# A change to a kernel

A Trainium2 kernel in raw Bass for eight cores. Each change is traced through the code before it is run; then its result is given, and at the end why.

## The inputs

From the reference program:

~~~python
D_MODEL = 2048
BATCH = 2
SEQ = 4096
DEPTH = 4
PLE_DIM = 256
ATTN_WIDTH = D_MODEL // 2
POOL_WIDTH = D_MODEL - ATTN_WIDTH
HEAD_DIM = 64
N_HEADS = ATTN_WIDTH // HEAD_DIM
N_KV_HEADS = max(1, N_HEADS // 8)
KV_GROUP = N_HEADS // N_KV_HEADS
WINDOW = 128
BLOCK = WINDOW
POOL_WINDOWS = (2, 4, 8, 16)
N_POOL_GROUPS = len(POOL_WINDOWS)
POOL_GROUP_DIM = POOL_WIDTH // N_POOL_GROUPS
REL_BUCKETS = 32
REL_MAX_DIST = 128
LN_EPS = 1e-5
DEEPNORM_ALPHA = (2.0 * DEPTH) ** 0.25
DEEPNORM_BETA = (8.0 * DEPTH) ** -0.25
Q_COLS = N_HEADS * HEAD_DIM
KV_COLS = N_KV_HEADS * HEAD_DIM
SPLIT_SIZES = (Q_COLS, KV_COLS, KV_COLS, ATTN_WIDTH, POOL_WIDTH, POOL_WIDTH)
SPLIT_POINTS = tuple(int(c) for c in np.cumsum(SPLIT_SIZES)[:-1])
IN_COLS = int(sum(SPLIT_SIZES))
def setup_inputs(seed: int = 0) -> dict:
    key = jax.random.key(seed)
    ks = jax.random.split(key, 14)
    f32 = jnp.float32
    x = jax.random.normal(ks[0], (BATCH, SEQ, D_MODEL), f32)
    p = jax.random.normal(ks[1], (DEPTH, BATCH, SEQ, PLE_DIM), f32)
    w_in = jax.random.normal(ks[2], (DEPTH, D_MODEL, IN_COLS), f32) * D_MODEL ** -0.5
    b_in = jax.random.normal(ks[3], (DEPTH, IN_COLS), f32) * 0.02
    w_out = jax.random.normal(ks[4], (DEPTH, D_MODEL, D_MODEL), f32) * (D_MODEL ** -0.5 * DEEPNORM_BETA)
    attn_sinks = jax.random.normal(ks[5], (DEPTH, N_HEADS), f32) * 0.5
    rel_bias = jax.random.normal(ks[6], (REL_BUCKETS, N_HEADS), f32) * 0.1
    w_pool = jax.random.normal(ks[7], (DEPTH, N_POOL_GROUPS, POOL_GROUP_DIM, POOL_GROUP_DIM), f32) * POOL_GROUP_DIM ** -0.5
    pool_scale = 1.0 + 0.1 * jax.random.normal(ks[8], (DEPTH, POOL_WIDTH), f32)
    w_ple = jax.random.normal(ks[9], (DEPTH, PLE_DIM, D_MODEL), f32) * PLE_DIM ** -0.5
    w_gate_ple = jax.random.normal(ks[10], (DEPTH, D_MODEL, D_MODEL), f32) * D_MODEL ** -0.5
    ln_gain = 1.0 + 0.02 * jax.random.normal(ks[11], (DEPTH, D_MODEL), f32)
    ln_bias = 0.02 * jax.random.normal(ks[12], (DEPTH, D_MODEL), f32)
    return {"x": x, "p": p, "w_in": w_in, "b_in": b_in, "w_out": w_out,
            "attn_sinks": attn_sinks, "rel_bias": rel_bias, "w_pool": w_pool,
            "pool_scale": pool_scale, "w_ple": w_ple, "w_gate_ple": w_gate_ple,
            "ln_gain": ln_gain, "ln_bias": ln_bias}
~~~

## The kernel

This version passes the check below. Parts that the changes do not touch are left out, as marked.

~~~python
import math
from contextlib import ExitStack
import numpy as np
import concourse.bass as bass
import concourse.mybir as mybir
from concourse.bass_utils import run_bass_kernel_spmd
F32 = mybir.dt.float32
BF16 = mybir.dt.bfloat16
U8 = mybir.dt.uint8
I32 = mybir.dt.int32
AF = mybir.ActivationFunctionType
ALU = mybir.AluOpType
AX = mybir.AxisListType
ESZ = {F32: 4, BF16: 2, U8: 1, I32: 4}
D = 2048
DC = 16
DEPTH = 4
B, S = 2, 4096
NCORES = 8
CHUNK = 1024
HALO = 512
T = CHUNK + HALO
NBLK = T // 128
KEEP = (NBLK - 1) * 128
ALPHA = (2.0 * DEPTH) ** 0.25
LN_EPS = 1e-5
SPLIT = 7
POOL_WINDOWS = (2, 4, 8, 16)
BIG = 1e30
NA = 34
CHUNK_AT = {"k": 0, "v": 1, "q": 2, "ga": 10, "u": 18, "gp": 26}
C_Q, C_K, C_GA, C_U, C_GP, C_PS, C_GAIN, C_BIAS, NCOL = 0, 8, 9, 17, 25, 33, 41, 57, 73
NSLOT = 5
ARENA_BYTES = 211456
class Arena:
    def __init__(self, tensor, size):
        self.t = tensor
        self.size = size
        self.top = 0
    def alloc(self, nbytes):
        off = (self.top + 31) // 32 * 32
        self.top = off + nbytes
        assert self.top <= self.size, ("SBUF arena overflow", self.top, self.size)
        return off
    def view(self, off, shape, dtype):
        n = int(np.prod(shape)) * ESZ[dtype]
        v = self.t[:, off:off + n].bitcast(dtype)
        if len(shape) == 1:
            return v
        names = "abcde"[:len(shape)]
        pat = "p (" + " ".join(names) + ") -> p " + " ".join(names)
        kw = {names[i]: shape[i] for i in range(len(shape) - 1)}
        return v.rearrange(pat, **kw)
    def new(self, shape, dtype):
        n = int(np.prod(shape)) * ESZ[dtype]
        off = self.alloc(n)
        return self.view(off, shape, dtype)
class Signal:
    def __init__(self, nc, stack, name, keys):
        self.sem = stack.enter_context(nc.semaphore(name))
        self.at = {k: i + 1 for i, k in enumerate(keys)}
        self.n = 0
    def __getitem__(self, key):
        return self.sem, self.at[key]
    def up(self, key):
        self.n += 1
        assert self.at[key] == self.n, key
        return self.sem, 1
class Landing:
    def __init__(self, nc, stack, name):
        self.sem = stack.enter_context(nc.semaphore(name))
        self.n = 0
    def up(self):
        self.n += 1
        return self.sem, 16
    def nth(self, n):
        return self.sem, 16 * n
class Slot:
    def __init__(self, kind, idx):
        self.kind, self.idx = kind, idx
        self.map = []
        self.score, self.turn, self.value = [], [], []
class Pass:
    def __init__(self, l, half):
        self.l, self.half = l, half
        self.b0, self.b1 = (l + 1, SPLIT) if half == "A" else (SPLIT, NBLK)
        self.nb = self.b1 - self.b0
        self.N = 128 * self.nb
        self.hal = 128 if half == "A" else 0
        self.wide = self.hal + self.N
        self.x0 = 128 * (self.b0 - 1)
        self.key0 = 0 if half == "A" else 1
        self.edge = 128 * (4 - self.b0) if half == "A" else None
        self.subs = [(j, i) for j in range(8) for i in range(self.nb)]
        seq = [("k", 0), ("v", 0), ("q", 0)]
        for j in range(8):
            a = "u" if j % 2 == 0 else "gp"
            ab = (j, j + 1) if j % 2 == 0 else (j - 1, j)
            seq += [(a, ab[0]), ("ga", j), ("g", 2 * j), (a, ab[1])]
            seq += [("q", j + 1)] if j < 7 else []
            seq += [("g", 2 * j + 1)]
        self.slots = [Slot(*k) for k in seq]
        last = len(seq) - 1
        for s in self.slots:
            if s.kind == "ga" and s.idx in (1, 3, 5):
                s.map.append(s.idx - 1)
            if s.kind == "q" and s.idx in (2, 4, 6):
                s.map.append(s.idx - 1)
        self.slots[-1].map = [6, 7]
        self.late = []
        lowest = [3 + max(6 * j - 1, 0) for j, _ in self.subs]
        latest = [last - 1] * len(self.subs)
        for n in reversed(range(len(self.subs) - 1)):
            latest[n] = max(latest[n + 1] - 1, lowest[n])
        at = 2
        for n, low in enumerate(lowest):
            at = min(max(at + 1, low, 3 + n * 45 // (len(self.subs) - 1)), latest[n])
            self.slots[at].score.append(n)
            self.slots[min(at + 2, last)].turn.append(n)
            (self.slots[at + 3].value if at + 3 <= last else self.late).append(n)
def pool_steps(p):
    return [2 + 2 * (pg + 2) + (2 if p.half == "A" else 0) - (0 if p.half == "A" else 1) for pg in range(4)]
def splits(n):
    return [(a, min(a + 512, n)) for a in range(0, n, 512)]
def build_program(n_layers):
    L = n_layers
    assert L == DEPTH
    nc = bass.Bass("TRN2", target_bir_lowering=False)
    def dram(name, shape, kind="ExternalInput"):
        return nc.dram_tensor(name, list(shape), F32, kind=kind).ap()
    xT_d = dram("xT", [DC, 128, T])
    pT_d = dram("pT", [L, 128, 2, T])
    wA_d = dram("wA", [L, NA, 128, 2048])
    wP_d = dram("wP", [L, 4, 128, 512])
    wG_d = dram("wG", [L, DC, 128, 2048])
    wO_d = dram("wO", [L, DC, 128, 2048])
    wE_d = dram("wE", [L, DC, 128, 256])
    cols_d = dram("cols", [128, L * NCOL])
    sink_d = dram("sink", [128, L * 16])
    vbias_d = dram("vbias", [128, L * 128])
    bias_d = dram("bias", [128, 16 * 256])
    mask_d = dram("mask", [128, 256])
    flag_d = dram("flag", [128, 8])
    invc_d = dram("invc", [128, 64])
    ident_d = dram("ident", [128, 128])
    out_d = dram("outT", [DC, 128, CHUNK], kind="ExternalOutput")
    stack = ExitStack()
    arena_t = stack.enter_context(nc.sbuf_tensor("arena", [128, ARENA_BYTES], U8))
    psum_t = stack.enter_context(nc.psum_tensor("psum", [128, 8, 512], F32))
    A = Arena(arena_t, ARENA_BYTES)
    x_off = A.alloc(DC * KEEP * 4)
    X = A.view(x_off, [DC, KEEP], F32)
    rxh = A.alloc(24576)
    rab = A.alloc(24576)
    ET = A.new([16, 256], BF16)
    KT = A.new([7 * 128], BF16)
    VT = A.new([7, 128], BF16)
    WS = A.new([NSLOT, 2048], BF16)
    Q_off = A.alloc(2 * 1280)
    SC = A.new([2, 2, 257], F32)
    PR = A.new([2, 2, 256], BF16)
    PTT = A.new([2, 2, 256], BF16)
# ... lines 163 to 166 left out
    WE = A.new([2, 256], BF16)
    WP = A.new([512], BF16)
    COLS = A.new([L, NCOL], F32)
    HALF = A.new([L, 24], F32)
    SINK = A.new([L, 8, 2], F32)
    VB = A.new([L, 128], F32)
    FLAG = A.new([8], F32)
    NEGF = A.new([1], F32)
    INVC = A.new([4, 16], F32)
    IDF = A.new([128], F32)
    IDENT = A.new([128], BF16)
    ONEF = A.new([128], F32)
    ONE = A.new([2], BF16)
    NEGM = A.new([2, 2], F32)
    SUM = A.new([2, 2], F32)
    REC = A.new([2, 2], F32)
    UC = A.new([8, 16], F32)
    ST = A.new([16], F32)
    VAR, TMP, RS, MR = (A.new([8], F32) for _ in range(4))
    def ring(s):
        return psum_t[:, 2 * s:2 * s + 2, :].rearrange("p a b -> p (a b)")
# ... lines 188 to 193 left out
    first, final = passes[0], passes[-1]
    no = {p: i for i, p in enumerate(passes)}
    def prev(p):
        return passes[no[p] - 1] if no[p] else None
    def xh(p, dc, a, b):
        if p is first:
            return A.view(x_off, [DC, KEEP * 2], BF16)[:, dc, KEEP * 2 - p.wide + a:KEEP * 2 - p.wide + b]
        return A.view(rxh, [DC, p.wide], BF16)[:, dc, a:b]
    def ab(p, j):
        return A.view(rab, [DC, p.N], BF16)[:, j, :]
    def big_tile(p, k):
        if p is first:
            return A.view(gt_off + k * 3072 if k < 4 else rxh, [768], F32)
        return A.view(gt_off + k * 2560, [p.N], F32)
    def gate_a(p, j):
        return big_tile(p, j % 2)
    def th_tile(p):
        return big_tile(p, 2)
    def gate_p(p, jb):
        return big_tile(p, 3 + jb % 2)
    def q_tile(p, j):
        if p is first:
            return A.view(rxh + 3072 + (j % 2) * 1536, [768], BF16)
        return A.view(Q_off + (j % 2) * 1280, [p.N], BF16)
    def u_tile(p):
        return A.view(rxh + 6144 if p is first else u_off, [16 + p.N], F32)
    def t_tile(p, k):
        if p is first:
            return A.view(rxh + 9312 + k * 1600, [400], F32)
        return A.view(t_off + k * 1344, [336], F32)
    def p_tile(p):
        return A.view(rxh + 12544 if p is first else pt_off, [2, p.N], BF16)
    def y_tile(p, k, dch):
        return A.view(gt_off + (k * 3072 if p is first else k * 2560), [2, p.N], BF16)[:, dch % 2, :]
    def diag_tile(q, k):
        return A.view(gt_off + 5120 + k * q.N * 4, [q.N], F32)
    def r_tile(q):
        return A.view(rab + 20480, [q.N], F32)
    def mr_tile(q):
        return A.view(gt_off + 5120, [q.N], F32)
    def diff_tile(p, j):
        return ab(p, 8 + (j + 2 if j < 6 else j))
    def edge_table(p):
        return A.view(rxh + 20480 if p is first else rab + 23552, [2, 256], BF16)
    def xrow(p, d):
        return X[:, d, p.x0:p.x0 + p.N]
# ... lines 240 to 254 left out
    through_no = {k: n for n, k in enumerate(through)}
    def bank(key):
        return ring(through_no[key] % 2) if key in through_no else spare_bank
    def sig(name, keys):
        return Signal(nc, stack, name, list(keys))
    of_subs = [(p, n) for p in passes for n in range(len(p.subs))]
    slots = [(p, s) for p in passes for s in p.slots]
# ... lines 262 to 268 left out
    def normed_at(d):
        return [] if d < 2 else [2 * d - 4, 2 * d - 3] if d < 4 else [d]
    chunk_mm = sig("chunk_mm", chunks)
    ple_mm = sig("ple_mm", rows)
    map_mm = sig("map_mm", [(p, jb) for p in passes for jb in range(8)])
# ... lines 274 to 289 left out
    init = sig("init", ["one", "onef", "ident", "half0", "half1", "half2", "sink", "negf"])
    table = sig("table", ["et"])
    v_out = sig("v_out", passes)
    carry = sig("carry", [(p, w) for p in passes if p.half == "A" for w in "kv"])
    ple_sum = sig("ple_sum", rows)
    th_done = sig("th_done", th_users)
# ... lines 296 to 308 left out
    table_in = Landing(nc, stack, "in_table")
    xh_in = {(p, k): Landing(nc, stack, "in_xh%d_%d" % (no[p], k)) for p in passes[:2] for k in range(8)}
    x_in = {(p, k): Landing(nc, stack, "in_x%d_%d" % (no[p], k)) for p in passes[:2] for k in range(4)}
    w_in = [Landing(nc, stack, "in_w%d" % k) for k in range(NSLOT)]
    we_in = [Landing(nc, stack, "in_we%d" % k) for k in range(2)]
# ... lines 314 to 316 left out
    NCONST = 6
    def last_sub(p):
        return p, len(p.subs) - 1
    def sub_before(p, n, k=1):
        i = sub_no[p, n] - k
        return of_subs[i] if i >= 0 else None
    def pe_program(pe):
        def free_bank(key):
            n = through_no[key]
            if n < 2:
                return
            p, kind, idx = through[n - 2]
            if kind == "k":
                pe.wait_ge(*k_out[p])
            elif kind == "v":
                pe.wait_ge(*v_out[p])
            elif kind == "q":
                pe.wait_ge(*q_out[p, idx])
            elif kind == "u":
                pe.wait_ge(*u_out[p, idx])
            elif kind in ("ga", "gp"):
                pe.wait_ge(*gate_in[p, kind, idx])
            elif kind == "g":
                pe.wait_ge(*th_out[p, kind, idx])
            elif kind == "e":
                pe.wait_ge(*ple_sum[p, idx])
            elif kind == "map":
                pe.wait_ge(*b_out[p, idx])
            elif kind == "o":
                pe.wait_ge(*y_out[p, idx])
            else:
                pe.wait_ge(*spread_out[p, kind])
        def weights(key):
            n = chunk_no[key]
            pe.wait_ge(*w_in[n % NSLOT].nth(n // NSLOT + 1))
            return WS[:, n % NSLOT, :].rearrange("p (a b) -> p a b", a=DC)
        def wide_chunk(p, key, a, b):
            free_bank(key)
            W = weights(key)
            out = bank(key)
            if key[1] == "k" and no[p] >= 2:
                pe.wait_ge(*xh_out[p, DC - 1])
            for dc in range(DC):
                if key[1] == "k" and no[p] < 2 and dc % 2 == 0:
                    pe.wait_ge(*xh_in[p, dc // 2].nth(1))
                for c, d in splits(b - a):
                    mm = pe.matmul(out[:, c:d], lhsT=W[:, dc, :], rhs=xh(p, dc, a + c, a + d), start=(dc == 0), stop=(dc == DC - 1))
            mm.then_inc(*chunk_mm.up(key))
        def v_chunk(p):
            key = (p, "v", 0)
            free_bank(key)
            W = weights(key)
            out = bank(key)
            for i in range(p.wide // 128):
                for dc in range(DC):
                    mm = pe.matmul(out[:, i * 128:(i + 1) * 128], lhsT=xh(p, dc, i * 128, (i + 1) * 128), rhs=W[:, dc, :],
                                   start=(dc == 0), stop=(dc == DC - 1))
            mm.then_inc(*chunk_mm.up(key))
        def out_chunk(p, d):
            key = (p, "o", d)
            free_bank(key)
            W = weights(key)
            out = bank(key)
            order = [8, 9, 10, 11, 12, 13, 0, 1, 2, 3, 4, 5, 6, 14, 15, 7]
            for k, c in enumerate(order):
                if d == 0:
                    if k == 0:
                        pe.wait_ge(*b_out[p, 5])
                    if c == 14:
                        pe.wait_ge(*b_out[p, 7])
                    if c == 0:
                        pe.wait_ge(*a_out[p, 7 * p.nb - 1])
                    if c == 7:
                        for n in p.late:
                            values(p, n)
                        pe.wait_ge(*a_out[last_sub(p)])
                for a, b in splits(p.N):
                    mm = pe.matmul(out[:, a:b], lhsT=W[:, c, :], rhs=ab(p, c)[:, a:b], start=(k == 0), stop=(k == DC - 1))
            mm.then_inc(*chunk_mm.up(key))
        def ple(p, d):
            key = (p, "e", d)
            if d == 0:
                pe.wait_ge(*pt_in.nth(no[p] + 1))
            n = DC * no[p] + d
            pe.wait_ge(*we_in[n % 2].nth(n // 2 + 1))
            free_bank(key)
            W = WE[:, n % 2, :].rearrange("p (a b) -> p a b", a=2)
            for kc in range(2):
                for a, b in splits(p.N):
                    mm = pe.matmul(bank(key)[:, a:b], lhsT=W[:, kc, :], rhs=p_tile(p)[:, kc, a:b], start=(kc == 0), stop=(kc == 1))
            mm.then_inc(*ple_mm.up((p, d)))
        def pool_map(p, jb):
            pg = jb // 2
            W = WP.rearrange("p (a b) -> p a b", a=2)
            key = (p, "map", jb)
            pe.wait_ge(*wp_in.nth(4 * no[p] + pg + 1))
            pe.wait_ge(*pool_step[p, 2 * pg + 1, pool_steps(p)[pg] - 1])
            if key in through_no:
                free_bank(key)
            else:
                pe.wait_ge(*score_in[last_sub(p) + (1,)])
            for kc in range(2):
                for a, b in splits(p.N):
                    mm = pe.matmul(bank(key)[:, a:b], lhsT=W[:, kc, (jb % 2) * 128:(jb % 2 + 1) * 128], rhs=diff_tile(p, 2 * pg + kc)[:, a:b],
                                   start=(kc == 0), stop=(kc == 1))
            mm.then_inc(*map_mm.up((p, jb)))
        def scores(p, n):
            j, i = p.subs[n]
            if n == 0:
                pe.wait_ge(*k_out[p])
                if p.half == "B":
                    pe.wait_ge(*carry[prev(p), "k"])
            pe.wait_ge(*q_out[p, j])
            if sub_before(p, n) is not None:
                pe.wait_ge(*score_in[sub_before(p, n) + (1,)])
            if n == 0 and no[p]:
                pe.wait_ge(*b_out[prev(p), 7])
            for hd in range(2):
                half = slice(64 * hd, 64 * hd + 64)
                mm = pe.matmul(score_bank[:, hd, 0:256], lhsT=q_tile(p, j)[half, i * 128:(i + 1) * 128],
                               rhs=KT[half, i * 128:(i + 2) * 128], start=True, stop=True)
            mm.then_inc(*score_mm.up((p, n)))
        def turns(p, n):
            P = PR[:, sub_no[p, n] % 2]
            pe.wait_ge(*prob_out[p, n, 1])
            if sub_before(p, n) is not None:
                pe.wait_ge(*turn_out[sub_before(p, n)])
            if n == 0 and no[p]:
                pe.wait_ge(*stat_step[prev(p), 0])
            for hd in range(2):
                for kc in range(2):
                    cols = slice(kc * 128, (kc + 1) * 128)
                    mm = pe.transpose(out=turn_bank[:, hd, cols], in_=P[:, hd, cols], identity=IDENT)
            mm.then_inc(*turn_mm.up((p, n)))
        def values(p, n):
            j, i = p.subs[n]
            PT = PTT[:, sub_no[p, n] % 2]
            if n == 0:
                pe.wait_ge(*v_out[p])
                if p.half == "B":
                    pe.wait_ge(*carry[prev(p), "v"])
            pe.wait_ge(*turn_out[p, n])
            if sub_before(p, n) is not None:
                pe.wait_ge(*a_out[sub_before(p, n)])
            for kc in range(2):
                for hd in range(2):
                    half = slice(64 * hd, 64 * hd + 64)
                    mm = pe.matmul(value_bank[half, 0:128], lhsT=VT[:, i + kc, half], rhs=PT[:, hd, kc * 128:(kc + 1) * 128],
                                   start=(kc == 0), stop=(kc == 1))
            mm.then_inc(*value_mm.up((p, n)))
        def stats(p, d):
            pe.wait_ge(*y_sq[p, d])
            if d == 0:
                pe.wait_ge(*turn_out[last_sub(p)])
            for k in range(2):
                for i in range(p.nb):
                    mm = pe.matmul(stat_bank[:, k * p.nb + i:k * p.nb + i + 1], lhsT=y_tile(p, k, d)[:, i * 128:(i + 1) * 128],
                                   rhs=ONE[:, 0:1], start=(d == 0 and k == 0 and i == 0), stop=(d == DC - 1), skip_group_check=True)
            mm.then_inc(*stat_mm.up((p, d)))
        def spread(q, k):
            key = (q, ("r", "mr")[k], 0)
            free_bank(key)
            pe.wait_ge(*stat_step[q, 14 + k])
            for a, b in splits(q.N):
                mm = pe.matmul(bank(key)[:, a:b], lhsT=ONEF, rhs=diag_tile(q, k)[:, a:b], start=True, stop=True)
            mm.then_inc(*spread_mm.up(key[:2]))
        pe.wait_ge(*init["ident"])
        for p in passes:
            q = prev(p)
            for s in p.slots:
                if s.kind == "v":
                    if q is not None:
                        stats(q, DC - 1)
                    v_chunk(p)
                elif s.kind == "k":
                    wide_chunk(p, (p, "k", 0), 0, p.wide)
                elif s.kind == "u":
                    wide_chunk(p, (p, "u", s.idx), max(p.hal - 16, 0), p.wide)
                else:
                    wide_chunk(p, (p, s.kind, s.idx), p.hal, p.wide)
                for n in s.score:
                    scores(p, n)
                if s.kind == "g":
                    ple(p, s.idx)
                for n in s.turn:
                    turns(p, n)
                for jb in s.map:
                    pool_map(p, jb)
                for n in s.value:
                    values(p, n)
            for d in range(DC):
                out_chunk(p, d)
                if d:
                    stats(p, d - 1)
                if d < 2 and q is not None:
                    spread(q, d)
        stats(final, DC - 1)
        spread(final, 0)
        spread(final, 1)
    def act_program(act):
        def col(p, k):
            return COLS[:, p.l, k:k + 1]
        def gate(p, kind, idx):
            key = (p, kind, idx)
            n = th_no[key]
            tile = gate_a(p, idx) if kind == "ga" else gate_p(p, idx)
            act.wait_ge(*chunk_mm[key])
            if idx > 1:
                act.wait_ge(*(a_out[p, (idx - 1) * p.nb - 1] if kind == "ga" else b_out[p, idx - 2]))
            act.activation(out=tile, in_=bank(key)[:, 0:p.N], func=AF.Identity,
                           bias=col(p, (C_GA if kind == "ga" else C_GP) + idx)).then_inc(*gate_in.up(key))
            if n:
                act.wait_ge(*th_done[th_users[n - 1]])
            act.wait_ge(*gate_in[key])
            act.activation(out=th_tile(p), in_=tile, func=AF.Tanh, scale=0.5).then_inc(*th_out.up(key))
        def tanh(p, d):
            key = (p, "g", d)
            act.wait_ge(*chunk_mm[key])
            act.wait_ge(*th_done[th_users[th_no[key] - 1]])
            act.activation(out=th_tile(p), in_=bank(key)[:, 0:p.N], func=AF.Tanh, scale=0.5).then_inc(*th_out.up(key))
        def spread(q, k):
            name = ("r", "mr")[k]
            act.wait_ge(*spread_mm[q, name])
            act.activation(out=r_tile(q) if k == 0 else mr_tile(q), in_=bank((q, name, 0))[:, 0:q.N],
                           func=AF.Copy).then_inc(*spread_out.up((q, name)))
        def ln_final(q, d):
            act.wait_ge(*ln_sub[q, d])
            act.activation(out=xrow(q, d), in_=xrow(q, d), func=AF.Identity, bias=col(q, C_BIAS + d),
                           scale=col(q, C_GAIN + d)).then_inc(*ln_out.up((q, d)))
        act.wait_ge(*const_in.nth(NCONST))
        act.wait_ge(*init["half2"])
        for p in passes:
            q = prev(p)
            for s in p.slots:
                key = (p, s.kind, s.idx)
                if s.kind == "k":
                    act.wait_ge(*chunk_mm[key])
                    if p.half == "B":
                        act.wait_ge(*carry[q, "k"])
# ... lines 556 to 559 left out
                elif s.kind == "q":
                    act.wait_ge(*chunk_mm[key])
                    if s.idx > 1:
                        act.wait_ge(*score_mm[p, (s.idx - 1) * p.nb - 1])
                    act.activation(out=q_tile(p, s.idx), in_=bank(key)[:, 0:p.N], func=AF.Identity,
                                   bias=col(p, C_Q + s.idx)).then_inc(*q_out.up((p, s.idx)))
                elif s.kind == "u":
                    act.wait_ge(*chunk_mm[key])
                    if s.idx:
                        act.wait_ge(*pool_step[p, s.idx - 1, pool_steps(p)[(s.idx - 1) // 2] - 1])
# ... lines 570 to 572 left out
                elif s.kind == "g":
                    tanh(p, s.idx)
                elif s.kind in ("ga", "gp"):
                    gate(p, s.kind, s.idx)
                for n in s.turn:
# ... lines 578 to 580 left out
                    act.activation(out=PTT[:, sub_no[p, n] % 2], in_=turn_bank, func=AF.Copy).then_inc(*turn_out.up((p, n)))
                for n in s.score:
                    k = sub_no[p, n] % 2
                    act.wait_ge(*score_in[p, n, 1])
# ... lines 585 to 587 left out
            for d in range(DC):
# ... lines 589 to 595 left out
                act.activation(out=y_tile(p, 1, d), in_=xrow(p, d), func=AF.Square).then_inc(*y_sq.up((p, d)))
                if d < 2 and q is not None:
                    spread(q, d)
        spread(final, 0)
# ... lines 600 to 602 left out
    def dve_program(dve):
        def gate(p, kind, idx):
            key = (p, kind, idx)
            tile = gate_a(p, idx) if kind == "ga" else gate_p(p, idx)
            dve.wait_ge(*th_out[key])
            dve.scalar_tensor_tensor(out=tile, in0=th_tile(p), scalar=1.0, in1=tile, op0=ALU.add, op1=ALU.mult).then_inc(*th_done.up(key))
        def residual(p, d):
            th = th_tile(p)
            dve.wait_ge(*th_out[p, "g", d])
            dve.wait_ge(*ple_mm[p, d])
            dve.scalar_tensor_tensor(out=th, in0=th, scalar=1.0, in1=bank((p, "e", d))[:, 0:p.N], op0=ALU.add,
                                     op1=ALU.mult).then_inc(*ple_sum.up((p, d)))
            if no[p] < 2 and d % 4 == 0:
                dve.wait_ge(*x_in[p, d // 4].nth(1))
            if no[p] >= 2:
                dve.wait_ge(*ln_out[passes[no[p] - 2], d])
            dve.wait_ge(*ple_sum[p, d])
            dve.scalar_tensor_tensor(out=xrow(p, d), in0=xrow(p, d), scalar=2.0 * ALPHA, in1=th, op0=ALU.mult,
                                     op1=ALU.add).then_inc(*th_done.up((p, "g", d)))
        def pool_mix(p, jb):
            key = (p, "map", jb)
            dve.wait_ge(*th_done[p, "gp", jb])
            dve.wait_ge(*map_mm[p, max(jb, 7) if jb >= 6 else jb])
            dve.scalar_tensor_tensor(out=ab(p, 8 + jb), in0=bank(key)[:, 0:p.N], scalar=HALF[:, p.l, 16 + jb:17 + jb],
                                     in1=gate_p(p, jb), op0=ALU.mult, op1=ALU.mult).then_inc(*b_out.up((p, jb)))
        def pooling(p, j, h):
            pg = j // 2
            w = POOL_WINDOWS[pg]
            u = u_tile(p)
            out = diff_tile(p, j)
            H = p.N // 2
            def up():
                pooled.append(len(pooled))
                return pool_step.up((p, j, pooled[-1]))
            def done():
                return pool_step[p, j, pooled[-1]]
            if h == 0:
                pooled.clear()
                dve.wait_ge(*u_out[p, j])
                if p.half == "A":
                    dve.tensor_scalar(out=u[:, p.edge:p.edge + 16], in0=u[:, p.edge:p.edge + 16], scalar1=FLAG[:, 0:1], scalar2=None,
                                      op0=ALU.mult).then_inc(*up())
                    dve.tensor_copy(out=UC[:, j, :], in_=u[:, p.N:p.N + 16]).then_inc(*up())
                else:
                    dve.tensor_copy(out=u[:, 0:16], in_=UC[:, j, :]).then_inc(*up())
            dve.wait_ge(*done())
            base = 16 + h * H
            src = u[:, base - (w - 1):base + H]
            for k in range(pg + 1):
                n = H + w - 2 ** (k + 1)
                off = 2 ** k
                dst = t_tile(p, k % 2)
                dve.tensor_tensor(out=dst[:, 0:n], in0=src[:, off:off + n], in1=src[:, 0:n], op=ALU.add).then_inc(*up())
                dve.wait_ge(*done())
                src = dst
            dve.scalar_tensor_tensor(out=out[:, h * H:(h + 1) * H], in0=src[:, 0:H], scalar=1.0 / w, in1=u[:, base:base + H],
                                     op0=ALU.mult, op1=ALU.subtract).then_inc(*up())
            if p.half == "A" and 0 <= p.edge - h * H < H:
                c = p.edge - h * H
                fix = t_tile(p, (pg + 1) % 2)[:, 0:16]
                dve.tensor_tensor(out=fix, in0=src[:, c:c + 16], in1=INVC[:, pg, :], op=ALU.mult).then_inc(*up())
                dve.wait_ge(*done())
                dve.tensor_tensor(out=out[:, p.edge:p.edge + 16], in0=fix, in1=u[:, base + c:base + c + 16],
                                  op=ALU.subtract).then_inc(*up())
        def score_sum(p, n):
            j, i = p.subs[n]
            k = sub_no[p, n] % 2
            pair = ET[:, 2 * j:2 * j + 2, :]
# ... lines 671 to 682 left out
            for hd in range(2):
                dve.tensor_tensor_reduce(out=SC[:, k, hd, 0:256], in0=score_bank[:, hd, 0:256], in1=pair[:, hd, :], scale=-0.125,
                                         scalar=SINK[:, p.l, j, hd:hd + 1], op0=ALU.add, op1=ALU.min,
                                         accum_out=NEGM[:, k, hd:hd + 1]).then_inc(*score_in.up((p, n, hd)))
        def score_norm(p, n):
            k = sub_no[p, n] % 2
            dve.wait_ge(*prob_exp[p, n, 1])
            dve.reciprocal(out=REC[:, k, :], in_=SUM[:, k, :]).then_inc(*prob_rec.up((p, n)))
            dve.wait_ge(*prob_rec[p, n])
            if sub_before(p, n, 2) is not None:
                dve.wait_ge(*turn_mm[sub_before(p, n, 2)])
            for hd in range(2):
                dve.tensor_scalar(out=PR[:, k, hd, :], in0=SC[:, k, hd, 0:256], scalar1=REC[:, k, hd:hd + 1], scalar2=None,
                                  op0=ALU.mult).then_inc(*prob_out.up((p, n, hd)))
        def attended(p, n):
            j, i = p.subs[n]
            cols = slice(i * 128, (i + 1) * 128)
            dve.wait_ge(*value_mm[p, n])
            dve.wait_ge(*th_done[p, "ga", j])
            dve.scalar_tensor_tensor(out=ab(p, j)[:, cols], in0=value_bank[:, 0:128], scalar=0.5, in1=gate_a(p, j)[:, cols],
                                     op0=ALU.mult, op1=ALU.mult).then_inc(*a_out.up((p, n)))
        def statistics(q):
            nb = q.nb
            def up(k):
                return stat_step.up((q, k))
            def need(k):
                dve.wait_ge(*stat_step[q, k])
# ... lines 710 to 728 left out
        def diagonals(q):
            nb = q.nb
            dve.wait_ge(*stat_step[q, 13])
            for k, v in enumerate((RS[:, 0:nb], MR[:, 0:nb])):
                dve.tensor_tensor(out=diag_tile(q, k).rearrange("p (a b) -> p a b", b=128), in0=IDF.unsqueeze(1).broadcast_to([128, nb, 128]),
                                  in1=v.unsqueeze(2).broadcast_to([128, nb, 128]), op=ALU.mult).then_inc(*stat_step.up((q, 14 + k)))
        def normalise(q, ds):
            for d in ds:
                dve.wait_ge(*spread_out[q, "r"])
                dve.tensor_tensor(out=xrow(q, d), in0=xrow(q, d), in1=r_tile(q), op=ALU.mult).then_inc(*ln_mul.up((q, d)))
            for d in ds:
                dve.wait_ge(*spread_out[q, "mr"])
                dve.wait_ge(*ln_mul[q, d])
                dve.tensor_tensor(out=xrow(q, d), in0=xrow(q, d), in1=mr_tile(q), op=ALU.subtract).then_inc(*ln_sub.up((q, d)))
        dve.memset(ONE, 1.0).then_inc(*init.up("one"))
        dve.memset(ONEF, 1.0).then_inc(*init.up("onef"))
        dve.wait_ge(*const_in.nth(NCONST))
        dve.tensor_copy(out=IDENT, in_=IDF).then_inc(*init.up("ident"))
        for k, c in enumerate((C_GA, C_GP, C_PS)):
            dve.tensor_scalar(out=HALF[:, :, 8 * k:8 * k + 8], in0=COLS[:, :, c:c + 8], scalar1=0.5, scalar2=None,
                              op0=ALU.mult).then_inc(*init.up("half%d" % k))
        dve.tensor_scalar(out=SINK, in0=SINK, scalar1=-1.0, scalar2=None, op0=ALU.mult).then_inc(*init.up("sink"))
        dve.tensor_scalar(out=NEGF, in0=FLAG[:, 0:1], scalar1=-1.0, scalar2=BIG, op0=ALU.add, op1=ALU.mult).then_inc(*init.up("negf"))
        dve.wait_ge(*init["negf"])
        pooled = []
        for p in passes:
            q = prev(p)
            scored, half_done = [], None
            for s in p.slots:
                for n in scored:
                    score_norm(p, n)
                scored = list(s.score)
                for n in s.score:
                    score_sum(p, n)
                if s.kind == "v":
                    if q is not None:
                        statistics(q)
                    dve.wait_ge(*chunk_mm[p, "v", 0])
                    if q is not None:
                        dve.wait_ge(*value_mm[last_sub(q)])
                    nv = p.wide // 128
                    dve.tensor_tensor(out=VT[:, p.key0:p.key0 + nv, :], in0=bank((p, "v", 0))[:, 0:p.wide].rearrange("p (a b) -> p a b", a=nv),
                                      in1=VB[:, p.l, :].unsqueeze(1).broadcast_to([128, nv, 128]), op=ALU.add).then_inc(*v_out.up(p))
                elif s.kind == "ga":
                    gate(p, "ga", s.idx)
                elif s.kind == "gp":
                    gate(p, "gp", s.idx)
                elif s.kind == "g":
                    residual(p, s.idx)
                if p is first and s.kind == "q" and s.idx == 0:
                    dve.wait_ge(*table_in.nth(2))
                    dve.scalar_tensor_tensor(out=ET, in0=ET, scalar=8.0, in1=PR[:, 0, 0, :].unsqueeze(1).broadcast_to([128, 16, 256]), op0=ALU.mult,
                                             op1=ALU.add).then_inc(*table.up("et"))
                    dve.wait_ge(*table["et"])
                for jb in s.map:
                    pool_mix(p, jb)
                for n in s.value:
                    attended(p, n)
                if half_done is not None:
                    pooling(p, half_done, 1)
                    half_done = None
                if s.kind == "u":
                    pooling(p, s.idx, 0)
                    half_done = s.idx
            for n in p.late:
                attended(p, n)
            if q is not None:
                dve.wait_ge(*b_out[p, 7])
                dve.wait_ge(*th_done[p, "g", DC - 1])
                diagonals(q)
            if p.half == "A":
                dve.wait_ge(*score_mm[last_sub(p)])
                dve.tensor_copy(out=KT[:, 0:128], in_=KT[:, p.N:p.N + 128]).then_inc(*carry.up((p, "k")))
                dve.wait_ge(*value_mm[last_sub(p)])
                dve.tensor_copy(out=VT[:, 0, :], in_=VT[:, p.nb, :]).then_inc(*carry.up((p, "v")))
            nx = passes[no[p] + 1] if 1 <= no[p] < len(passes) - 1 else None
            def next_copy(k):
                a = nx.x0 - nx.hal
                dve.wait_ge(*ln_out[q, k])
                dve.tensor_copy(out=xh(nx, k, 0, nx.wide), in_=X[:, k, a:a + nx.wide]).then_inc(*xh_out.up((nx, k)))
            for d in range(DC):
                if q is not None:
                    normalise(q, normed_at(d))
                if nx is not None:
                    for k in normed_at(d - 1):
                        next_copy(k)
                    if d == DC - 1:
                        next_copy(d)
                dve.wait_ge(*chunk_mm[p, "o", d])
                dve.wait_ge(*th_done[p, "g", DC - 1])
                dve.scalar_tensor_tensor(out=xrow(p, d), in0=bank((p, "o", d))[:, 0:p.N], scalar=2.0, in1=xrow(p, d), op0=ALU.mult,
                                         op1=ALU.add).then_inc(*y_out.up((p, d)))
        statistics(final)
# ... lines 822 to 824 left out
    def pool_program(pool):
        def load(key):
            p, kind, idx = key
            n = chunk_no[key]
            if n >= NSLOT:
                pool.wait_ge(*chunk_mm[chunks[n - NSLOT]])
            src = wG_d[p.l, idx] if kind == "g" else wO_d[p.l, idx] if kind == "o" else wA_d[p.l, CHUNK_AT[kind] + idx]
            pool.dma_start(out=WS[:, n % NSLOT, :], in_=src).then_inc(*w_in[n % NSLOT].up())
        def x_copy(p, k):
            for_two = xT_d[2 * k:2 * k + 2, :, (p.b0 * 128 - p.hal):p.b1 * 128].rearrange("a p t -> p a t")
            if p is first:
                dst = A.view(x_off, [DC, KEEP * 2], BF16)[:, 2 * k:2 * k + 2, KEEP * 2 - p.wide:]
            else:
                dst = A.view(rxh, [DC, p.wide], BF16)[:, 2 * k:2 * k + 2, :]
            pool.dma_start(out=dst, in_=for_two).then_inc(*xh_in[p, k].up())
        for p in passes:
            for s in p.slots:
                key = (p, s.kind, s.idx)
                if s.kind == "g":
                    if s.idx == 0:
                        if p is not first:
                            pool.wait_ge(*ple_mm[prev(p), DC - 1])
                        pool.dma_start(out=p_tile(p), in_=pT_d[p.l][:, :, p.b0 * 128:p.b1 * 128]).then_inc(*pt_in.up())
                    n = DC * no[p] + s.idx
                    if n >= 2:
                        pool.wait_ge(*ple_mm[rows[n - 2]])
                    pool.dma_start(out=WE[:, n % 2, :], in_=wE_d[p.l, s.idx]).then_inc(*we_in[n % 2].up())
                if s.kind == "gp" and s.idx % 2 == 1:
                    n = 4 * no[p] + s.idx // 2
                    if n:
                        pool.wait_ge(*map_mm[passes[(n - 1) // 4], 2 * ((n - 1) % 4) + 1])
                    pool.dma_start(out=WP, in_=wP_d[p.l, s.idx // 2]).then_inc(*wp_in.up())
                load(key)
                if p is first and s.kind == "k":
                    for k in range(8):
                        x_copy(p, k)
                if p is first and s.kind == "u" and s.idx == 0:
                    pool.dma_start(out=ET.rearrange("p a b -> p (a b)"), in_=bias_d).then_inc(*table_in.up())
                    pool.dma_start(out=PR[:, 0, 0, :], in_=mask_d).then_inc(*table_in.up())
            for d in range(DC):
                load((p, "o", d))
                if p is first and d == 4:
                    pool.wait_ge(*ple_mm[p, DC - 1])
                    pool.wait_ge(*b_out[p, 7])
                    pool.wait_ge(*score_mm[last_sub(p)])
                if p is first and 4 <= d < 12:
                    x_copy(passes[1], d - 4)
    def sp_program(sp):
        for dst, src in ((COLS.rearrange("p a b -> p (a b)"), cols_d), (SINK.rearrange("p a b c -> p (a b c)"), sink_d),
                         (VB.rearrange("p a b -> p (a b)"), vbias_d), (FLAG, flag_d),
                         (INVC.rearrange("p a b -> p (a b)"), invc_d), (IDF, ident_d)):
            sp.dma_start(out=dst, in_=src).then_inc(*const_in.up())
        for p in passes[:2]:
            for k in range(4):
                if k:
                    sp.wait_ge(*chunk_mm[p, "g", 4 * k - 4])
                elif p is first:
                    sp.wait_ge(*chunk_mm[p, "k", 0])
                else:
                    sp.wait_ge(*chunk_mm[first, "g", DC - 1])
                sp.dma_start(out=X[:, 4 * k:4 * k + 4, p.x0:p.x0 + p.N],
                             in_=xT_d[4 * k:4 * k + 4, :, p.b0 * 128:p.b1 * 128].rearrange("a p t -> p a t")).then_inc(*x_in[p, k].up())
        for p in passes[-2:]:
            for d in range(DC):
                sp.wait_ge(*ln_out[p, d])
                sp.dma_start(out=out_d[d][:, p.b0 * 128 - HALO:p.b1 * 128 - HALO], in_=xrow(p, d)).then_inc(*out_done.up())
        sp.wait_ge(*out_done.nth(2 * DC))
    block = stack.enter_context(nc.Block())
    block.tensor(pe_program)
# ... lines 894 to 900 left out
def _t5_bucket(dist):
    max_exact = 16
    d = np.maximum(dist, 0)
    d_f = np.maximum(d, 1).astype(np.float64)
    large = max_exact + (np.log(d_f / max_exact) / math.log(128 / max_exact) * (32 - max_exact)).astype(np.int64)
    large = np.minimum(large, 31)
    return np.where(d < max_exact, d, large)
def _const_tables():
# ... lines 909 to 915 left out
    head = np.zeros((4, 16), np.float32)
    for pg, w in enumerate(POOL_WINDOWS):
        std[pg] = 1.0 / w
        head[pg] = 1.0 / np.minimum(t + 1, w)
    return bucket, mask, std, head
def _pair_cols(j):
    return np.concatenate([64 * j + np.arange(64), 512 + 64 * j + np.arange(64)])
# ... lines 923 to 925 left out
    def chunk(cols):
        w = w_in[:, cols]
        return w.reshape(DC, 128, 128).transpose(1, 0, 2).reshape(128, 2048)
# ... lines 929 to 934 left out
    for kind, lists in where.items():
# ... lines 936 to 949 left out
    def ochunks(w, kc):
        r = w.reshape(kc, 128, DC, 128).transpose(2, 1, 0, 3)
        return np.ascontiguousarray(r).reshape(DC, 128, kc * 128)
# ... lines 953 to 959 left out
_PROG_CACHE = {}
def _get_prog(n_layers):
    if n_layers not in _PROG_CACHE:
        _PROG_CACHE[n_layers] = build_program(n_layers)
    return _PROG_CACHE[n_layers]
def _run_layers(x_full, inp, layers):
# ... lines 966 to 978 left out
    sink = np.tile(np.concatenate([w[6] for w in lw])[None], (128, 1)).astype(np.float32)
    vbias = np.tile(np.concatenate([w[7] for w in lw])[None], (128, 1)).astype(np.float32)
    p_all = np.asarray(inp["p"], np.float32)
    in_maps = []
    for c in range(NCORES):
# ... lines 984 to 994 left out
        first = ch == 0
        in_maps.append({
# ... lines 997 to 1000 left out
            "invc": np.tile((inv_head if first else inv_std).reshape(1, 64), (128, 1)).astype(np.float32),
# ... lines 1002 to 1010 left out
def kernel(**inputs):
    x = np.asarray(inputs["x"], np.float32)
    return _run_layers(x, inputs, list(range(DEPTH)))
~~~

## The check

Each version is built for the chip and then run in the instruction-level simulator with its race detector on. The run must end, and the outputs must be finite and agree with the reference within bounds. A version can fail by a data race, a semaphore race, a deadlock, NaN or inf, wrong values, a read of memory that it has not written, or a refusal by the build. The simulator fills memory that was never written with NaN and refuses most reads of bytes that still belong to an earlier tile. The race detector takes semaphore waits and drains, with what follows from them, as order. Queue order serves between TensorE's matmuls and transposes, except in the row-tile case below; on another engine it does not order a compute instruction's write after an earlier compute instruction's read, whatever the distance. It also counts as data races, when nothing orders them, two engines on one PSUM bank and 32-partition quadrant, reads included; two matmuls from different row tiles of one tiling mode into one bank and quadrant; and two Pool instructions in which different Q7 cores both read or both write the same 16 partitions, the cores being counted from each operand's start partition. A wait on an engine's compute instruction covers its earlier compute instructions. Most reads of SBUF or PSUM bytes last written under another tensor's name are refused, padding included.

## Change 1, to the kernel above

~~~diff
--- before.py
+++ after.py
@@ -92,29 +92,27 @@
         self.key0 = 0 if half == "A" else 1
         self.edge = 128 * (4 - self.b0) if half == "A" else None
         self.subs = [(j, i) for j in range(8) for i in range(self.nb)]
-        seq = [("k", 0), ("v", 0), ("q", 0)]
+        seq = [("k", 0), ("q", 0), ("v", 0)] if (l, half) == (0, "A") else [("k", 0), ("v", 0), ("q", 0)]
         for j in range(8):
             a = "u" if j % 2 == 0 else "gp"
             ab = (j, j + 1) if j % 2 == 0 else (j - 1, j)
-            seq += [(a, ab[0]), ("ga", j), ("g", 2 * j), (a, ab[1])]
+            seq += [("ga", j), (a, ab[0])]
             seq += [("q", j + 1)] if j < 7 else []
-            seq += [("g", 2 * j + 1)]
+            seq += [("g", 2 * j), (a, ab[1]), ("g", 2 * j + 1)]
         self.slots = [Slot(*k) for k in seq]
         last = len(seq) - 1
         for s in self.slots:
-            if s.kind == "ga" and s.idx in (1, 3, 5):
-                s.map.append(s.idx - 1)
             if s.kind == "q" and s.idx in (2, 4, 6):
+                s.map.append(s.idx - 2)
+            if s.kind == "ga" and s.idx in (2, 4, 6):
                 s.map.append(s.idx - 1)
         self.slots[-1].map = [6, 7]
         self.late = []
-        lowest = [3 + max(6 * j - 1, 0) for j, _ in self.subs]
-        latest = [last - 1] * len(self.subs)
-        for n in reversed(range(len(self.subs) - 1)):
-            latest[n] = max(latest[n + 1] - 1, lowest[n])
-        at = 2
-        for n, low in enumerate(lowest):
-            at = min(max(at + 1, low, 3 + n * 45 // (len(self.subs) - 1)), latest[n])
+        at = 3
+        for n, (j, _) in enumerate(self.subs):
+            at = max(at, 6 * j, 3 + n * 43 // (len(self.subs) - 1))
+            if len(self.slots[at].score) == 2:
+                at += 1
             self.slots[at].score.append(n)
             self.slots[min(at + 2, last)].turn.append(n)
             (self.slots[at + 3].value if at + 3 <= last else self.late).append(n)
@@ -357,11 +355,24 @@
             if key[1] == "k" and no[p] >= 2:
                 pe.wait_ge(*xh_out[p, DC - 1])
             for dc in range(DC):
-                if key[1] == "k" and no[p] < 2 and dc % 2 == 0:
+                if key[1] == "k" and no[p] == 1 and dc % 2 == 0:
                     pe.wait_ge(*xh_in[p, dc // 2].nth(1))
                 for c, d in splits(b - a):
                     mm = pe.matmul(out[:, c:d], lhsT=W[:, dc, :], rhs=xh(p, dc, a + c, a + d), start=(dc == 0), stop=(dc == DC - 1))
             mm.then_inc(*chunk_mm.up(key))
+        def first_chunks(p, keys):
+            for key in keys:
+                free_bank(key)
+            for dc in range(DC):
+                if dc % 2 == 0:
+                    pe.wait_ge(*xh_in[p, dc // 2].nth(1))
+                for key in keys:
+                    W = weights(key)
+                    a = 0 if key[1] == "k" else p.hal
+                    for c, d in splits(p.wide - a):
+                        mm = pe.matmul(bank(key)[:, c:d], lhsT=W[:, dc, :], rhs=xh(p, dc, a + c, a + d), start=(dc == 0), stop=(dc == DC - 1))
+                    if dc == DC - 1:
+                        mm.then_inc(*chunk_mm.up(key))
         def v_chunk(p):
             key = (p, "v", 0)
             free_bank(key)
@@ -480,11 +491,14 @@
             for a, b in splits(q.N):
                 mm = pe.matmul(bank(key)[:, a:b], lhsT=ONEF, rhs=diag_tile(q, k)[:, a:b], start=True, stop=True)
             mm.then_inc(*spread_mm.up(key[:2]))
-        pe.wait_ge(*init["ident"])
         for p in passes:
             q = prev(p)
             for s in p.slots:
-                if s.kind == "v":
+                if p is first and s.idx == 0 and s.kind in ("k", "q"):
+                    if s.kind == "q":
+                        first_chunks(p, [(p, "k", 0), (p, "q", 0)])
+                        pe.wait_ge(*init["ident"])
+                elif s.kind == "v":
                     if q is not None:
                         stats(q, DC - 1)
                     v_chunk(p)
@@ -638,6 +652,8 @@
                 return pool_step[p, j, pooled[-1]]
             if h == 0:
                 pooled.clear()
+                if j == 6:
+                    dve.wait_ge(*map_mm[p, 5])
                 dve.wait_ge(*u_out[p, j])
                 if p.half == "A":
                     dve.tensor_scalar(out=u[:, p.edge:p.edge + 16], in0=u[:, p.edge:p.edge + 16], scalar1=FLAG[:, 0:1], scalar2=None,
@@ -775,7 +791,7 @@
                     gate(p, "gp", s.idx)
                 elif s.kind == "g":
                     residual(p, s.idx)
-                if p is first and s.kind == "q" and s.idx == 0:
+                if p is first and s.kind == "v":
                     dve.wait_ge(*table_in.nth(2))
                     dve.scalar_tensor_tensor(out=ET, in0=ET, scalar=8.0, in1=PR[:, 0, 0, :].unsqueeze(1).broadcast_to([128, 16, 256]), op0=ALU.mult,
                                              op1=ALU.add).then_inc(*table.up("et"))
@@ -855,9 +871,10 @@
                         pool.wait_ge(*map_mm[passes[(n - 1) // 4], 2 * ((n - 1) % 4) + 1])
                     pool.dma_start(out=WP, in_=wP_d[p.l, s.idx // 2]).then_inc(*wp_in.up())
                 load(key)
-                if p is first and s.kind == "k":
+                if p is first and s.kind == "v":
                     for k in range(8):
                         x_copy(p, k)
+                    pool.wait_ge(*xh_in[p, 5].nth(1))
                 if p is first and s.kind == "u" and s.idx == 0:
                     pool.dma_start(out=ET.rearrange("p a b -> p (a b)"), in_=bias_d).then_inc(*table_in.up())
                     pool.dma_start(out=PR[:, 0, 0, :], in_=mask_d).then_inc(*table_in.up())
~~~

### Trace

1. Hunks in order.
- Slot order: each j becomes ga j, u/gp, q j+1, g 2j, u/gp, g 2j+1. The first pass starts k, q, v.
- Maps: even maps move to q slots, odd ones to ga slots; 6 and 7 stay in the last slot.
- Score placement: up to two scores per slot.
- `first_chunks`: k and q of the first pass are interleaved over dc. The `init["ident"]` wait moves behind them.
- `pooling` gains a wait on `map_mm[p, 5]` at j = 6.
- The ET combination moves to the v slot.
- Pool: the x copies move behind the v load, followed by a wait on `xh_in[p, 5]`.

2. Slot numbers. ga j is slot 3+6j, then first u/gp +1, q j+1 +2, g 2j +3, second u/gp +4, g 2j+1 +5. For j = 7: ga 45, gp6 46, g14 47, gp7 48, g15 49. The last slot is still 49 and still g15, so `chunk_mm[first, "g", DC - 1]` on SP still follows every read of the first xh. Those bf16 columns occupy bytes 3840 to 5632 of each 5632-byte row, and X of the first pass occupies bytes 0 to 3072, so its early loads do not touch them.

3. Do k and q clash in `first_chunks`? Pass 0/A has nb 6, N 768, wide 896. k writes columns 0–512 and 512–896, q writes 0–512 and 512–768. `ring` gives two banks per parity; with through numbers 0 and 1 these are banks 0–1 and 2–3. Each bank holds one open group, started at dc 0. `free_bank` returns for n < 2. The increments come k then q, matching the new slot order. The lists `through`, `chunks`, `th_users` and the `gate_in` keys are built in lines left out; `slots` exists there for such derivations, but this cannot be read.

4. Can the first copies deadlock? Pool issues loads 0, 1, 2 without a wait, eight copies, then waits on a DMA already issued. Loads 3 and 4 need no wait, and ET and mask are issued at u0 (slot 4). Load 5 waits for k, which needs only `xh_in` and weights 0 and 1. DVE at slot 2 waits for `chunk_mm` of v and `table_in.nth(2)`; neither needs a later DVE instruction. The chain ends.

5. Is ET ready, and is the mask in PR safe? The first score is at slot 3; ET is combined in slot 2 and closed by `dve.wait_ge(*table["et"])`. PR is rewritten by `score_norm` only in slot 4, behind that wait.

6. Was the early `ident` wait needed by k or q? They read WS and xh, each with its own landing wait. IDENT, ONE and ONEF are read later, after `pe.wait_ge(*init["ident"])`; "one" and "onef" precede "ident" in that semaphore's keys.

7. Score positions. nb = 6: n = 0, 1 at slot 3; 2 at 4; 11, 12 at 13; 23, 24 at 24; 35 at 35; 36, 37 at 36; 42, 43 at 42; 47 at 46. nb = 5: 35, 36 at 42; 39 at 46. Doubles stand alone; slots next to them hold one at most. Each score is at slot ≥ 6j, while q j is at 6j−1 for j ≥ 1; q 0 stands before slot 3, where the first score is. Value slots end at 49, so `late` is empty, and `out_chunk` still waits for `a_out[last_sub(p)]`.

8. Can a double slot deadlock? Take s = 13, n = 11, 12. PE scores 12 waits `score_in[11,1]`; DVE in slot 13 first norms 10, which needs turn 8 (at 10, turn 12), then sums 11. At slot 14 DVE norms 11 and 12: turns 9 (slot 13) and 10 (slot 14). PE in slot 14 needs `score_in[12,1]` for scores 13, which DVE gave in slot 13, and so reaches turn 10. At slot 15 turns 11 and 12 need probabilities from DVE slot 14 and the ACT copy of 11. PE then runs values 10 in that slot. At slot 16 values 12 waits `a_out` of 11, which DVE gives on `value_mm` 11. A cycle would need a second double directly behind or with one slot between; step 7 has none.

9. Do two-deep buffers hold? REC, SUM and SC of n follow the norm of n−2, since at most two share a slot: the norm precedes `score_sum(n)` on DVE, ACT's exponent waits on `score_in[p, n, 1]`, and `reciprocal` waits on `prob_exp`. PR has `turn_mm` of n−2. The hidden waits in `score_sum` and before the PTT copy are unchanged and keyed by n.

10. Maps and WP. Map 0 runs in slot 11, yet its WP load is issued at gp1, slot 13. Does Pool get there? Before it comes load 12, which waits for chunk 7, and the WE load of row 2, which waits for `ple_mm` row 0 (slot 6). All are before slot 11. Map 2 (slot 23): Pool at gp3, slot 25, needs `map_mm` 1 (slot 15), chunk 19 and row 4 (slot 18). Maps 6 and 7 (slot 49): WP at slot 48 needs map 5 at slot 39. No cycle.

11. diff tiles. diff 0/1 are ab 10/11, 2/3 are 12/13, 4/5 and 6/7 both 14/15. Pooling 6 at slot 40 overwrites ab 14, which maps 4 and 5 read; the new `dve.wait_ge(*map_mm[p, 5])` orders that, and map 5 is at slot 39 on PE with no need of pooling 6. `pool_mix` 2 writes ab 10 after map 2, which covers maps 0 and 1. diff 1 finishes in slot 8, before map 0. The u tile rewrite at slot 7 waits for pooling 0, finished in slot 5.

12. Gates. `attended` for j falls at slot ≥ 6j+3, the ga slot, where DVE runs `gate` before it. ga 7 (slot 45) waits for sub 35, attended at 38. gp6 at 46 waits `b_out` 4, slot 35. `pool_mix` 0 at 11 follows gp0 at 10. With th users following slots, each ACT wait is on an earlier DVE slot.

13. ga0 now comes before u0 and writes `gt_off`, where the previous pass's y tiles lie. Stats of row 15 run before the v chunk on PE, and ACT waits `chunk_mm` of ga0, which covers them. The th tile shares bytes with `mr_tile`; that read precedes the `y_out` of row 15, from which `y_sq`, the stats and ga0 follow.

14. PSUM reuse, provided through follows PE's issue order: gp0, q2, map0, g2, e2. e2 waits `b_out` 0 from slot 11; map 1 waits `ple_sum` of row 3 from slot 14; q3 waits `b_out` 1 from slot 15. None looks ahead.

15. Weighing. No fault follows from the printed lines. The riskiest access is map 0 reading WP ahead of the gp1 slot, closed by `pe.wait_ge(*wp_in.nth(4 * no[p] + pg + 1))` and Pool's five-slot lead. The remaining doubt is whether the hidden key lists follow the slots. The forecast is a pass.

Verdict before the run: it passes the check (chance of passing: 86 in 100).

### Result

The version passed the check. It also gave the right result on a Trainium2 chip.

## Why change 1 passed

A near version deadlocked:

~~~text
DeadlockException: Deadlock detected!
simulate(): machine quiescent with 5 timeline(s) still parked — deadlock:
  Core 0: DVE waits for an instruction of its own.
  Core 0: DVE is stuck at I-28137 (EventSemaphore, just before kernel.py:699): prob_out (Sem130) is 0 and must be >= 2. DVE I-28152 (TensorScalarPtr, kernel.py:713) would add 1, but comes 17 instructions after this wait, on the same engine; 607 more instructions would add to it.
[cut]
~~~

From that version to this one:

~~~diff
--- before.py
+++ after.py
@@ -97,5 +97,5 @@
             a = "u" if j % 2 == 0 else "gp"
             ab = (j, j + 1) if j % 2 == 0 else (j - 1, j)
-            seq += [(a, ab[0]), ("ga", j)]
+            seq += [("ga", j), (a, ab[0])]
             seq += [("q", j + 1)] if j < 7 else []
             seq += [("g", 2 * j), (a, ab[1]), ("g", 2 * j + 1)]
@@ -103,17 +103,15 @@
         last = len(seq) - 1
         for s in self.slots:
-            if s.kind == "ga" and s.idx in (1, 3, 5):
-                s.map.append(s.idx - 1)
-            if s.kind == "u" and s.idx in (2, 4, 6):
+            if s.kind == "q" and s.idx in (2, 4, 6):
+                s.map.append(s.idx - 2)
+            if s.kind == "ga" and s.idx in (2, 4, 6):
                 s.map.append(s.idx - 1)
         self.slots[-1].map = [6, 7]
         self.late = []
-        lowest = [max(6 * j, 3) for j, _ in self.subs]
-        latest = [last - 1] * len(self.subs)
-        for n in reversed(range(len(self.subs) - 1)):
-            latest[n] = max(latest[n + 1] - 1, lowest[n])
-        at = 2
-        for n, low in enumerate(lowest):
-            at = min(max(at + 1, low, 3 + n * 43 // (len(self.subs) - 1)), latest[n])
+        at = 3
+        for n, (j, _) in enumerate(self.subs):
+            at = max(at, 6 * j, 3 + n * 43 // (len(self.subs) - 1))
+            if len(self.slots[at].score) == 2:
+                at += 1
             self.slots[at].score.append(n)
             self.slots[min(at + 2, last)].turn.append(n)
~~~

`score_sum` writes `SC[:, k, hd, 0:256]` with `k = sub_no[p, n] % 2`, so the sum of n must follow the norm of n−2. `score_norm` runs one slot later, through `scored = list(s.score)`. Three scores in one slot would make DVE wait for its own later instruction.

The near version did that in the first pass. With 48 subs and `last` 49, `latest` counts down from 48 to 3 at n = 2, and `lowest` holds n = 1 and 0 at 3. `min(..., latest[n])` therefore put n = 0, 1 and 2 in slot 3.

The message agrees: `prob_out` is 0 and must reach 2, sub 0's second count. One increment plus 607 more makes 608, two for each of 304 subs, so none had run. The wait is in `score_sum`, for n = 2: the near version's line 713, the `PR` write of `score_norm`, is line 695 of the first kernel, so its line 699 is line 681 there, among the left-out lines 671 to 682 of `score_sum`.

This version drops `latest`. `at = max(at, 6 * j, 3 + n * 43 // (len(self.subs) - 1))` gives slots 3, 3, 4, and no slot of any pass gets three. The guard `if len(self.slots[at].score) == 2:` never fires on these shapes. The rule comes from the code and the message. This version's chip run was right; the near version on a chip: not run.

The trace in hindsight. Steps 7 to 9 decided it: the placement recounts correctly, and "at most two share a slot" is the needed bound.

Step 8 asks only about doubles, and there "A cycle would need a second double directly behind or with one slot between" holds. It is not a general rule: the near run's cycle is three scores in one slot, with no second double, and step 9's bound is what excludes that.

Step 15 named the WP read as the riskiest access; the near run points to score placement instead.

Steps 3, 12 and 14 rested on key lists left out, and step 9 on hidden waits in `score_sum`. The pass settles that those lists fit the new slot order.

To carry over. When a software schedule places work into slots, count the items per slot for every pass and compare them with the buffer depth, especially where a backward limit meets a lower bound and can pile items up.
